# A change to a kernel

A Trainium2 kernel in raw Bass. Each change is traced through the code before it is run; then its result is given, and at the end why.

## The inputs

From the reference program:

~~~python
D_MODEL = 1024
BATCH = 1
SEQ = 1024
DEPTH = 1
DEC_BATCH = 1
DEC_SEQ = 32
PAST_LEN = 512
CHUNK = 64
D_PLE = 256
D_MIX = D_MODEL
D_A = D_MIX // 4
H_A = 4
GMLP_CHUNK = 128
D_B = D_MIX // 4
CONV_W = 3
D_C = D_MIX // 2
H_C = 4
DV_C = D_C // H_C
DK_C = DV_C // 2
GATE_RANK = 16
GATE_TAU = 16.0
D_FF = 2816
EPS = 1e-6
SPLIT_SIZES = (D_A, D_A, D_B, D_B, D_B, H_C * DK_C, H_C * DK_C, D_C, D_C, GATE_RANK)
P_TOT = sum(SPLIT_SIZES)
SPLIT_IDX = tuple(int(s) for s in np.cumsum(SPLIT_SIZES)[:-1])
kernel_name = "hybrid_streaming_gmlp_conv_gla_step"
_drawn_inputs = setup_inputs
def setup_inputs(seed: int = 0) -> dict:
    key = jax.random.key(seed)
    ks = jax.random.split(key, 32)
    def nrm(k, shape, scale=1.0):
        return jax.random.normal(k, shape, jnp.float32) * scale
    def gain(k, shape):
        return 1.0 + 0.05 * jax.random.normal(k, shape, jnp.float32)
    return {
        "x_prompt": nrm(ks[0], (BATCH, SEQ, D_MODEL)),
        "x_sample": nrm(ks[1], (DEC_BATCH, DEC_SEQ, D_MODEL)),
        "p_prompt": nrm(ks[2], (DEPTH, BATCH, SEQ, D_PLE)),
        "p_sample": nrm(ks[3], (DEPTH, DEC_BATCH, DEC_SEQ, D_PLE)),
        "state_conv": nrm(ks[4], (DEPTH, DEC_BATCH, CONV_W - 1, D_B)),
        "state_gla": nrm(ks[5], (DEPTH, DEC_BATCH, H_C, DK_C, DV_C), 0.5),
        "norm_ffn1": gain(ks[6], (DEPTH, D_MODEL)),
        "w_ffn1_gate": nrm(ks[7], (DEPTH, D_MODEL, D_FF), D_MODEL ** -0.5),
        "w_ffn1_up": nrm(ks[8], (DEPTH, D_MODEL, D_FF), D_MODEL ** -0.5),
        "w_ffn1_down": nrm(ks[9], (DEPTH, D_FF, D_MODEL), D_FF ** -0.5),
        "norm_mix": gain(ks[10], (DEPTH, D_MODEL)),
        "w_in": nrm(ks[11], (DEPTH, D_MODEL, P_TOT), D_MODEL ** -0.5),
        "w_s": nrm(ks[12], (DEPTH, H_A, GMLP_CHUNK, GMLP_CHUNK), GMLP_CHUNK ** -0.5),
        "b_s": 1.0 + 0.01 * jax.random.normal(ks[13], (DEPTH, H_A, GMLP_CHUNK), jnp.float32),
        "conv_w": nrm(ks[14], (DEPTH, CONV_W, D_B), CONV_W ** -0.5),
        "w_gate2": nrm(ks[15], (DEPTH, GATE_RANK, H_C * DK_C), GATE_RANK ** -0.5),
        "b_gate2": nrm(ks[16], (DEPTH, H_C * DK_C), 0.1),
        "gla_norm": gain(ks[17], (DEPTH, D_C)),
        "w_o": nrm(ks[18], (DEPTH, D_MIX, D_MODEL), D_MIX ** -0.5),
        "norm_ffn2": gain(ks[19], (DEPTH, D_MODEL)),
        "w_ffn2_gate": nrm(ks[20], (DEPTH, D_MODEL, D_FF), D_MODEL ** -0.5),
        "w_ffn2_up": nrm(ks[21], (DEPTH, D_MODEL, D_FF), D_MODEL ** -0.5),
        "w_ffn2_down": nrm(ks[22], (DEPTH, D_FF, D_MODEL), D_FF ** -0.5),
        "norm_ple": gain(ks[23], (DEPTH, D_MODEL)),
        "w_ple_gate": nrm(ks[24], (DEPTH, D_MODEL, D_MODEL), D_MODEL ** -0.5),
        "w_ple_proj": nrm(ks[25], (DEPTH, D_PLE, D_MODEL), D_PLE ** -0.5),
        "final_norm": gain(ks[26], (D_MODEL,)),
    }
def setup_inputs(seed=0):
    import zlib
    import numpy as np
    out = dict(_drawn_inputs(seed))
    spreads = {}
    factors = {'b_s': 8.0, 'gla_norm': 3.966, 'norm_ffn2': 3.879, 'norm_ple': 8.0}
    for name, (base, spread) in spreads.items():
        noise = np.random.default_rng([zlib.crc32(name.encode()), seed]).standard_normal(out[name].shape)
        drawn = base * np.exp(spread * noise) if base else spread * noise
        out[name] = __import__('jax').numpy.asarray(drawn.astype(out[name].dtype))
    for name, factor in factors.items():
        out[name] = (out[name] * factor).astype(out[name].dtype)
    return out
~~~

## The kernel

This version passes the check below. Parts that the changes do not touch are left out, as marked.

~~~python
from contextlib import ExitStack
import concourse.bass as bass
from concourse import mybir
P = 128
F32 = mybir.dt.float32
F32R = mybir.dt.float32r
ALU = mybir.AluOpType
ACT = mybir.ActivationFunctionType
def hybrid_trunk(nc, a, o):
    (y_prompt, y_sample, conv_prompt, gla_prompt, conv_sample, gla_sample, v_sample) = o
    depth, batch, seq, d_ple = a["p_prompt"].shape
    _, dec_batch, dec, d = a["x_sample"].shape[0:1] + a["x_sample"].shape[0:1] + a["x_sample"].shape[1:]
    assert depth == 1 and batch == 1 and dec_batch == 1
    ff = a["w_ffn1_gate"].shape[2]
    T = seq + dec
    KT = d // P
    FT = ff // P
    NB = 3
    TB = T // NB
    assert TB * NB == T and TB <= 512 and FT % 2 == 0
    NTILE = seq // P
    heads, dk, dv = a["state_gla"].shape[2:]
# ... lines 23 to 29 left out
    assert dec <= L and 2 * dk == P and dv == P and d_a == 2 * P
# ... lines 31 to 37 left out
    assert FT % 2 == 0 and KT % 2 == 0 and TQ * 4 == T and 2 * TQ == HT
# ... lines 39 to 46 left out
    assert UNITS % 2 == 0 and UP_UNITS % 2 == 0 and CHUNKS[-1][1] - CHUNKS[-1][0] < KP
    SET_A, SET_B = 0, 1
# ... lines 49 to 101 left out
    order = [(idx, m) for m in range(KP - 1) for idx in (0, 1, 2)]
    order += [(0, KP - 1)] + [(3, m) for m in range(KP)] + [(1, KP - 1), (2, KP - 1)]
    order += [(4, m) for m in range(KP)] + [(5, m) for m in range(KP)]
    for n, key in enumerate(order):
        X_OP_AT[1][key] = 5 * KP + 2 + n + 1
    for m in range(KP):
        X_OP_AT[1][6, m] = 11 * KP + 3
    def t3_at(f, m, late=False):
        if f == 0:
            return m + 1
        if m < KP - 1:
            return KP + (KP - 1) * late + m + 1
        return KP + 2 * (KP - 1) + late + 1
    ctx = ExitStack()
    with ctx:
        base = (nc.sbuf_base + 63) // 64 * 64
        top = [base]
        def at(name, shape, dt=F32, offset=None):
            n = 4
            for s in shape[1:]:
                n *= s
            if offset is None:
# ... lines 124 to 130 stand in the diff
        eps = at("eps", [P, 1])
# ... lines 132 to 137 stand in the diff
        late = x
        SLOT = 2 * KP * HT * 4
        OPS = top[0]
# ... lines 141 to 147 stand in the diff
        SLOT_OF = ((0, 1, 2, 3, 4, 5, 6), (4, 5, 6, 0, 2, 1, 3))
        HOLE = SLOT // 2 - HT * 4
        wpair = [at(f"wpair{b}", [P, KT, 2 * P], F32, STAGE + b * 2 * KT * P * 4) for b in range(2)]
        WOP = 2 * KP * P * 4
        wr_hi = [at(f"wr_hi{n}", [P, KP, P], F32R, RING + n * WOP) for n in range(NPROD)]
        wr_lo = [at(f"wr_lo{n}", [P, KP, P], F32R, RING + n * WOP + WOP // 2) for n in range(NPROD)]
        wr_raw = [at(f"wr_raw{n}", [P, KP, P], F32, RING + n * WOP + WOP // 2) for n in range(NPROD)]
        sr = at("sr", [P, 4, HT], F32, SPARE + P)
        hq = at("hq", [P, NPROD, HT], F32, x_at + KT // 2 * T * 4)
# ... lines 157 to 163 stand in the diff
        xin_s = at("xin_s", [P, d], F32, SPARE)
        x_scratch = at("x_scratch", [P, d], F32, SPARE + d * 4)
        assert NTILE * d * 4 <= 2 * SLOT and KP * T * 4 == SLOT
        xh = at("xh", [P, KT, T], F32R, OPS)
        xl = at("xl", [P, KT, T], F32R, OPS + 2 * SLOT)
        mix = at("mix", [P, 12, T], F32, OPS + 4 * SLOT)
        K_, KE, V_, VA, Q_ = 0, 2, 4, 8, 10
        top[0] = RING
        st_a = at("st_a", [P, 10, P])
        st_q = at("st_q", [P, heads, P])
        ke_n = at("ke_n", [P, 2, 2 * P])
        v_n = at("v_n", [P, D_C])
        a_t = at("a_t", [P, heads, P])
        va_n = at("va_n", [P, d_a])
        ws_t = at("ws_t", [P, heads, P])
        bias = at("bias", [P, NPAIR, P])
        s0 = at("s0", [P, NPAIR, P])
        s1 = at("s1", [P, NPAIR, P])
        s_in = at("s_in", [P, NPAIR, P])
        decay = at("decay", [P, NPAIR, 2 * NTILE + 1])
        w2 = at("w2", [P, 2 * P])
        ln = at("ln", [P, 16])
# ... lines 186 to 188 left out
        assert top[0] <= SPARE
# ... lines 190 to 195 left out
        assert RING + 6 * WOP + T * 4 <= SPARE + P
# ... lines 197 to 206 left out
        assert h32.manual_sbuf_range[1] <= OPS + 2 * SLOT + HOLE and top[0] <= OPS + 4 * SLOT
# ... lines 208 to 212 left out
        assert (NTILE + 1) * d_ple * 4 <= 3 * WOP and 2 * d * 4 <= 2 * WOP
        gl = mix[0:GL_ROWS, V_, :]
        gl_parts = at("gl_parts", [P, T], F32R, offset=st_a.manual_sbuf_range[0])[0:GL_ROWS]
        w2_parts = at("w2_parts", [P, 2 * P], F32R, offset=v_n.manual_sbuf_range[0])[0:GL_ROWS]
# ... lines 217 to 221 left out
        r_gate = at("r_gate", [P, T], offset=ke_n.manual_sbuf_range[0])
        assert ke_n.manual_sbuf_range[0] + T * 4 <= a_t.manual_sbuf_range[1] and 3 * ZW <= 4 * T
        ps = ctx.enter_context(nc.psum_tensor("ps", [P, 8, 512], F32))
        SETS = (0, 3)
# ... lines 226 to 259 left out
        ones_set = sem("ones_set")
# ... lines 261 to 277 left out
        inv_set = sem("inv_set")
# ... lines 279 to 333 left out
        oinv_set = sem("oinv_set")
# ... lines 335 to 410 left out
        r_sample = ps[:, SETS[SET_A], TB:TB + dec]
        r_sample_ffn = ps[:, 4, TB:TB + dec]
        def or_sample(h):
            return ps[:, SETS[g_r[1][0]], TB + h * dec:TB + (h + 1) * dec]
# ... lines 415 to 441 left out
        def rank_columns(b):
            return wst[b][:, :, 0:rank].unsqueeze(2).broadcast_to([P, KT, 3, rank])
# ... lines 444 to 463 left out
        assert n_rows <= 48
# ... lines 465 to 478 left out
        def _(sp):
# ... lines 480 to 572 left out
            for i, c in enumerate(tiles):
                load(u_va[0] + i, column_tile(a["w_in"], slice(c * P, c * P + P)))
                if i == 1:
# ... lines 576 to 582 left out
                    for h in range(heads):
                        sp.dma_start(bias[64 * (h % 2):64 * (h % 2) + 64, h // 2, :],
                                     a["b_s"][0, h:h + 1, :].broadcast_to([64, P])).then_inc(mix_in, 16)
# ... lines 586 to 622 left out
            for j in range(KT):
# ... lines 624 to 632 left out
                if j == 3:
                    sp.wait_ge(p_lo, NROUND)
                    sp.dma_start(g_final[:], a["final_norm"].rearrange("(o n) -> o n", o=1)
                                 .broadcast_to([P, d])).then_inc(gf_in, 16)
# ... lines 637 to 646 left out
        def _(pool):
# ... lines 648 to 653 left out
            def w_sums(u, i=0):
# ... lines 655 to 663 left out
                                   ).then_inc(s_sum, 1)
                pool.wait_ge(s_sum, nth(4, u, 1, i))
                pool.tensor_tensor(wr_raw[2][:, m], wr_raw[3][:, m], w_block(u, 1, 1, npair), ALU.subtract
                                   ).then_inc(s_sum, 1)
                if not first:
                    pool.wait_ge(prod, made(u - 1, 4, i))
                if u == UNITS:
                    pool.wait_ge(w_lo, u_wo[-1] + 1)
                pool.tensor_tensor(wr_raw[4][:, m], w_block(u, 1, 1, npair), w_block(u, 2, 1, npair),
                                   ALU.subtract).then_inc(s_sum, 1)
                if not first:
                    pool.wait_ge(prod, made(u - 1, 5, i))
                pool.wait_ge(s_sum, nth(4, u, 2, i))
                pool.tensor_tensor(wr_raw[5][:, m], w_block(u, 1, 2, npair), wr_raw[2][:, m], ALU.subtract
                                   ).then_inc(s_sum, 1)
            def ffn(f):
                u = UNITS * f
                if f == 0:
                    w_sums(u)
                w_sums(u + 1)
                with pool.Fori(0, PAIRS - 1) as i:
                    w_sums(u + 2, i)
# ... lines 686 to 694 stand in the diff
            pool.memset(reset[:], 1.0).then_inc(reset_set, 1)
            pool.wait_ge(reset_set, 1)
            pool.memset(reset[:].rearrange("p (b n) -> p b n", n=dec)[:, 0:T // dec:L // dec, 0:1], 0.0
                        ).then_inc(reset_set, 1)
            for m, big in ((keep_hi, 3e38), (keep_lo, -3e38)):
                pool.memset(m[:], big).then_inc(mask_set, 1)
            pool.wait_ge(mask_set, 2)
            for m in (keep_hi, keep_lo):
                pool.memset(m[0:L, L:P], 0.0).then_inc(mask_set, 1)
            pool.wait_ge(mask_set, 4)
            for m in (keep_hi, keep_lo):
                pool.affine_select(out=m[:], in_=m[:], compare_op=ALU.is_ge, fill=0.0, base=0,
                                   pattern=[[1, P]], channel_multiplier=-1).then_inc(mask_set, 1)
            pool.wait_ge(ws_landed, 16)
            pool.memset(ws_in[0:L, :, L:P], 0.0).then_inc(ws_masked, 1)
            pool.memset(ke_n[:], 0.0).then_inc(zeroed, 1)
            pool.memset(s0[:], 0.0).then_inc(zeroed, 1)
            for c in range(NPAIR):
                pool.wait_ge(e_pos, c + 1)
                pool.tensor_copy(decay[:, c, 0:2 * NTILE], mix[:, Q_ + c, L - 1:seq:L])
                pool.tensor_copy(decay[:, c, 2 * NTILE:2 * NTILE + 1], mix[:, Q_ + c, T - 1:T]
                                 ).then_inc(decay_set, 1)
# ... lines 717 to 774 left out
        def _(act):
            def split_hi(n, width=P):
# ... lines 777 to 783 left out
                if width == rank:
                    act.activation(rank_parts(b, 0), rank_columns(b), ACT.Copy).then_inc(w_hi, 1)
                else:
                    act.activation(wh[b][:], staged(n)[:], ACT.Copy).then_inc(w_hi, 1)
# ... lines 788 to 794 left out
            def x_copy(t):
                act.wait_ge(xt_full, t + 1)
                act.activation(x[:, :, rows_of(t)], x_ps(t)[:, :, 0:rows_of(t).stop - t * P], ACT.Copy
                               ).then_inc(xt_act, 1)
            def x_hi(norm, j):
                act.activation(xh_of(norm, j), x[:, j, :], ACT.Copy, scale=gain(norm, j)).then_inc(xg_hi, 1)
# ... lines 801 to 818 left out
            def norm_copies(norm):
                act.wait_ge(r_full, norm + 1)
                act.activation(r[:, 0:seq].rearrange("p (b n) -> p b n", b=2), ps[:, 6:8, :], ACT.Copy)
                act.activation(r[:, seq:T], r_sample if norm % 2 else r_sample_ffn, ACT.Copy
                               ).then_inc(r_set, 1)
            def w_op_hi(u, idx, i=0):
# ... lines 825 to 834 left out
                act.activation(wr_hi[idx][:, 0:npair], src, ACT.Copy).then_inc(wop_hi, 1)
            def x_part_hi(f, idx, m):
                k, t = {0: (1, 1), 1: (2, 1), 5: (2, 2)}[idx]
                act.activation(x_op_hi(f, idx)[:, m, :], x_block(k, t, m), ACT.Copy,
                               scale=gain(2 * f, 2 * m + k - 1)).then_inc(xop_hi, 1)
            def y12(f, m, idx):
                act.activation(x_op_raw(f, idx)[:, m, :], x_block(1, 2, m), ACT.Copy,
                               scale=gain(2 * f, 2 * m)).then_inc(y12_set, 1)
            def t1_hi(f, m, n):
                act.wait_ge(t1_raw, n)
                act.activation(x_op_hi(f, 3)[:, m, :], x_op_raw(f, 3)[:, m, :], ACT.Copy,
                               scale=gain(2 * f, 2 * m)).then_inc(xop_hi, 1)
            def t2_hi(f, m):
                act.wait_ge(t2_raw, KP * f + m + 1)
                act.activation(x_op_hi(f, 2)[:, m, :], x_op_raw(f, 2)[:, m, :], ACT.Copy
                               ).then_inc(xop_hi, 1)
            def t3_late_hi(m):
                act.wait_ge(t3_raw, t3_at(1, m, True))
                act.activation(x_op_hi(1, 4)[:, m, :], x_op_raw(1, 4)[:, m, :], ACT.Copy).then_inc(xop_hi, 1)
            def p_hi_round(g):
                w = min(4 * P, T - 4 * P * g)
                act.wait_ge(p_full, g + 1)
                act.activation(hp_hi[:, :, 4 * P * g:4 * P * g + w], p_ps(g)[:, :, 0:w], ACT.Copy).then_inc(p_hi, 1)
            def t4_hi(f):
                act.wait_ge(t4_raw, (KP + 1) * (f + 1))
                act.activation(x_op_hi(f, 6)[:], x_op_raw(f, 6)[:], ACT.Copy).then_inc(xop_hi, 1)
            def first_sum(u, idx, dst, i=0):
                act.wait_ge(prod, made(u, idx, i))
                act.activation(two(dst), product_of(u, idx), ACT.Copy).then_inc(act_rd, 1)
            def silu(q):
                act.activation(sr[:, q, :], sr[:, q, :], ACT.Silu).then_inc(silu_set, 1)
            def h_part_hi(u, n):
# ... lines 867 to 870 left out
                act.activation(x_op_hi(f, n)[:, 0:p1 - p0], x_op_raw(f, n)[:, KP - (p1 - p0):KP], ACT.Copy
# ... lines 872 to 961 left out
            def ffn_rest(f):
                up(f, 0)
                with act.Fori(0, PAIRS - 2) as i:
                    gate(f, 1, i)
                    up(f, 1, i)
                gate(f, PAIRS - 1)
                up(f, PAIRS - 1, last=True)
                for w in range(DOWN_UNITS):
                    down(f, w)
            def first_gate_end(f):
                u = UNITS * f
                norm_copies(2 * f)
                w_op_hi(u + 1, 0)
                w_op_hi(u + 1, 1)
                w_op_hi(u + 1, 3)
                w_op_hi(u + 1, 2)
                w_op_hi(u + 1, 4)
                act.wait_ge(g_set, 3 * PAIRS * f + 1)
                silu(0)
                w_op_hi(u + 1, 5)
                act.wait_ge(g_set, 3 * PAIRS * f + 2)
                silu(2)
# ... lines 984 to 989 stand in the diff
            x_square(2)
            x_copy(3)
            w_op_hi(0, 0)
            w_op_hi(0, 1)
            x_square(3)
            act.wait_ge(cols_set, 1)
            wait_copied(act, HALF_TILES)
            for m in range(KP):
                x_part_hi(0, 0, m)
            for m in range(KP):
                x_part_hi(0, 1, m)
            x_square(4)
            w_op_hi(0, 3)
            w_op_hi(0, 2)
            x_copy(5)
            x_square(5)
            w_op_hi(0, 4)
            x_copy(6)
            x_square(6)
            x_copy(7)
            x_square(7)
            x_square(8)
# ... lines 1012 to 1024 left out
            act.activation(x_op_hi(0, 4)[:], x_op_raw(0, 4)[:], ACT.Copy).then_inc(xop_hi, 1)
# ... lines 1026 to 1037 left out
            act.activation(w2_parts, w2[0:GL_ROWS, :], ACT.Copy).then_inc(w2_set, 1)
            act.wait_ge(free[g_gl[0]], released[g_gl[0]][g_gl[1]])
            act.activation(gl_parts, gl, ACT.Copy).then_inc(gl_set, 1)
# ... lines 1041 to 1064 left out
            def mixers(p, e, w=P):
# ... lines 1066 to 1073 left out
                for m in range(2):
                    last = act.activation(st_q[64 * m:64 * m + 64, m:heads:2, 0:w],
                                          mix[64 * m:64 * m + 64, Q_:Q_ + 2, bass.ds(t * P, w)], ACT.Copy)
# ... lines 1077 to 1080 left out
                act.activation(wh[n % 2][:], wst[n % 2][:], ACT.Copy).then_inc(w_hi, 1)
# ... lines 1082 to 1084 left out
                act.activation(v_n[0:w, :], ps[0:w, 3, :], ACT.Copy).then_inc(v_n_set, 1)
# ... lines 1086 to 1088 left out
                act.activation(mix[:, V_:V_ + heads, bass.ds(t * P, w)],
                               ps[:, 6, :].rearrange("p (h i) -> p h i", h=heads)[:, :, 0:w], ACT.Copy
# ... lines 1091 to 1104 left out
            def conv_first(c):
# ... lines 1106 to 1109 left out
                act.activation(cacc, zp[:, c, 0:ZW - 2], ACT.Copy, scale=cols[:, tap:tap + 1]
# ... lines 1111 to 1115 left out
            def y_part(k):
# ... lines 1117 to 1128 left out
                act.activation(xh[:, k, :], y_of(k), ACT.Copy).then_inc(y_hi, 1)
# ... lines 1130 to 1199 left out
            for j in range(KT):
                if j == 0:
# ... lines 1202 to 1204 left out
                    act.activation(wph[:, :, 0:P], wpst[:, :, 0:P], ACT.Copy).then_inc(wp_hi, 1)
# ... lines 1206 to 1209 left out
                if j == 0:
                    act.activation(wph[:, :, P:d], wpst[:, :, P:d], ACT.Copy).then_inc(wp_hi, 1)
# ... lines 1212 to 1247 left out
        @block.vector
        def _(dve):
            def split_lo(n, width=P):
                b = n % 2
                dve.wait_ge(w_hi, n + 1)
                if width == rank:
                    dve.tensor_tensor(rank_parts(b, 1), rank_columns(b), rank_parts(b, 0).bitcast(F32),
                                      ALU.subtract).then_inc(w_lo, 1)
                else:
                    dve.tensor_tensor(wl[b][:], staged(n)[:], wh[b][:].bitcast(F32), ALU.subtract
                                      ).then_inc(w_lo, 1)
            def x_lo(norm, j):
                dve.wait_ge(xg_hi, xg_before(norm) + j + 1)
                dve.scalar_tensor_tensor(xl_of(norm, j), x[:, j, :], gain(norm, j),
                                         xh_of(norm, j).bitcast(F32), ALU.mult, ALU.subtract
                                         ).then_inc(xg_lo, 1)
            def x_copy(t):
                dve.wait_ge(xt_full, t + 1)
                dve.tensor_copy(x[:, :, rows_of(t)], x_ps(t)[:, :, 0:rows_of(t).stop - t * P]
                                ).then_inc(xt_dve, 1)
            def finish_norm(norm):
                dve.wait_ge(rms_set, norm + 1)
# ... lines 1270 to 1275 stand in the diff
                    dve.wait_ge(sq_added, (KT - 1) * (norm - 1) + j - 1)
                dve.tensor_tensor(sum_of[norm][:], sum_of[norm][:], sq_of(norm, j)[:], ALU.add
                                  ).then_inc(sq_added, 1)
            def w_op_lo(u, idx, i=0):
                npair = pairs_of(u)
                m = slice(0, npair)
                dve.wait_ge(wop_hi, nth(NPROD, u, HI_AT[idx], i))
                if idx in (0, 1, 6):
                    n, k = {0: (1, 1), 1: (1, 2), 6: (2, 2)}[idx]
                    src = w_block(u, n, k, npair)
                else:
                    if idx in (2, 3):
                        dve.wait_ge(s_sum, nth(4, u, 4 if idx == 2 else 2, i))
                    src = wr_raw[idx][:, m]
                dve.tensor_tensor(wr_lo[idx][:, m], src, wr_hi[idx][:, m].bitcast(F32), ALU.subtract
                                  ).then_inc(wop_lo, 1)
            def w_sum(u, n):
                npair = pairs_of(u)
                m = slice(0, npair)
                wait_w_pair(dve, u)
                if n == 1:
                    dve.wait_ge(prod, made(u - 1, 3))
                    dve.tensor_tensor(wr_raw[3][:, m], w_block(u, 2, 1, npair), w_block(u, 2, 2, npair), ALU.add
                                      ).then_inc(s_sum, 1)
                elif n == 2:
                    dve.wait_ge(s_sum, nth(4, u, 1))
                    dve.tensor_tensor(wr_raw[2][:, m], wr_raw[3][:, m], w_block(u, 1, 1, npair), ALU.subtract
                                      ).then_inc(s_sum, 1)
                elif n == 3:
                    dve.wait_ge(prod, made(u - 1, 4))
                    dve.tensor_tensor(wr_raw[4][:, m], w_block(u, 1, 1, npair), w_block(u, 2, 1, npair),
                                      ALU.subtract).then_inc(s_sum, 1)
                else:
                    dve.wait_ge(prod, made(u - 1, 5))
                    dve.wait_ge(s_sum, nth(4, u, 2))
                    dve.tensor_tensor(wr_raw[5][:, m], w_block(u, 1, 2, npair), wr_raw[2][:, m], ALU.subtract
                                      ).then_inc(s_sum, 1)
            def x_part_lo(f, idx, m):
                k, t = {0: (1, 1), 1: (2, 1), 5: (2, 2)}[idx]
                dve.wait_ge(xop_hi, X_OP_AT[f][idx, m])
                dve.scalar_tensor_tensor(x_op_lo(f, idx)[:, m, :], x_block(k, t, m),
                                         gain(2 * f, 2 * m + k - 1), x_op_hi(f, idx)[:, m, :].bitcast(F32),
                                         ALU.mult, ALU.subtract).then_inc(xop_lo, 1)
            def t1_sum(f, m0, m1):
                dve.tensor_tensor(x_op_raw(f, 3)[:, m0:m1, :], x_block(1, 2)[:, m0:m1], x_block(1, 1)[:, m0:m1],
                                  ALU.subtract).then_inc(t1_raw, 1)
            def t3_sum(f, m):
                dve.wait_ge(y12_set, t3_at(f, m))
                dve.scalar_tensor_tensor(x_op_raw(f, 4 if f == 0 else 2)[:, m, :], x_block(2, 2, m),
                                         gain(2 * f, 2 * m + 1), x_op_raw(f, 2)[:, m, :],
                                         ALU.mult, ALU.subtract).then_inc(t3_raw, 1)
            def t3_late_sum(m):
                dve.wait_ge(y12_set, t3_at(1, m, True))
                dve.scalar_tensor_tensor(x_op_raw(1, 4)[:, m, :], x_block(2, 2, m), gain(2, 2 * m + 1),
                                         x_op_raw(1, 4)[:, m, :], ALU.mult, ALU.subtract).then_inc(t3_raw, 1)
# ... lines 1331 to 1335 left out
            def t2_lo(f, m):
                dve.wait_ge(xop_hi, X_OP_AT[f][2, m])
                dve.tensor_tensor(x_op_lo(f, 2)[:, m, :], x_op_raw(f, 2)[:, m, :],
                                  x_op_hi(f, 2)[:, m, :].bitcast(F32), ALU.subtract).then_inc(xop_lo, 1)
            def t1_lo(f, m):
                dve.wait_ge(xop_hi, X_OP_AT[f][3, m])
                dve.scalar_tensor_tensor(x_op_lo(f, 3)[:, m, :], x_op_raw(f, 3)[:, m, :], gain(2 * f, 2 * m),
                                         x_op_hi(f, 3)[:, m, :].bitcast(F32), ALU.mult, ALU.subtract
                                         ).then_inc(xop_lo, 1)
            def t3_late_lo(m):
                dve.wait_ge(xop_hi, X_OP_AT[1][4, m])
                dve.tensor_tensor(x_op_lo(1, 4)[:, m, :], x_op_raw(1, 4)[:, m, :],
                                  x_op_hi(1, 4)[:, m, :].bitcast(F32), ALU.subtract).then_inc(xop_lo, 1)
            def t4_sums(f):
                for m in range(KP):
                    dve.scalar_tensor_tensor(x_op_raw(f, 6)[:, m, :], x_block(2, 1, m), gain(2 * f, 2 * m + 1),
                                             x_op_hi(f, 2)[:, m, :].bitcast(F32), ALU.mult, ALU.subtract
# ... lines 1353 to 1355 left out
                dve.tensor_tensor(x_op_raw(f, 6)[:], x_op_raw(f, 6)[:], x_op_lo(f, 2)[:].bitcast(F32),
                                  ALU.subtract).then_inc(t4_raw, 1)
            def t4_lo(f):
                dve.wait_ge(xop_hi, X_OP_AT[f][6, 0])
                dve.tensor_tensor(x_op_lo(f, 6)[:], x_op_raw(f, 6)[:], x_op_hi(f, 6)[:].bitcast(F32),
                                  ALU.subtract).then_inc(xop_lo, 1)
# ... lines 1362 to 1381 left out
            def h_part_lo(u, n):
# ... lines 1383 to 1387 left out
                dve.tensor_tensor(x_op_lo(f, n)[:, low], x_op_raw(f, n)[:, low],
                                  x_op_hi(f, n)[:, 0:p1 - p0].bitcast(F32), ALU.subtract).then_inc(hop_lo, 1)
# ... lines 1390 to 1427 left out
            def h_sums(k, i=0):
                dve.wait_ge(h_set, 3 * k + 3 + 3 * i)
                dve.tensor_tensor(hq[:, 4, :], hq[:, 5, :], hq[:, 3, :], ALU.subtract).then_inc(t_set, 1)
                dve.wait_ge(t_set, 4 * k + 1 + 4 * i)
                dve.tensor_tensor(hq[:, 2, :], hq[:, 4, :], hq[:, 0, :], ALU.add).then_inc(t_set, 1)
                dve.tensor_tensor(hq[:, 3, :], hq[:, 3, :], hq[:, 0, :], ALU.subtract).then_inc(t_set, 1)
# ... lines 1434 to 1438 left out
            def h_last_sum(u, k, i=0):
                dve.wait_ge(dve_rd, drained(u, 4, i))
                dve.wait_ge(t_set, 4 * k + 2 + 4 * i)
                dve.tensor_tensor(hq[:, 6, :], hq[:, 1, :], hq[:, 2, :], ALU.subtract).then_inc(t_set, 1)
# ... lines 1443 to 1630 left out
            dve.tensor_tensor(x_op_lo(0, 4)[:], x_op_raw(0, 4)[:], x_op_hi(0, 4)[:].bitcast(F32), ALU.subtract
# ... lines 1632 to 1658 left out
            dve.tensor_tensor(w2_parts[rows_], w2[rows_, :], w2_parts[rows_].bitcast(F32), ALU.subtract
# ... lines 1660 to 1662 left out
            dve.tensor_tensor(gl_parts[rows_], gl[rows_], gl_parts[rows_].bitcast(F32), ALU.subtract
# ... lines 1664 to 1679 left out
            for c in range(NPAIR):
# ... lines 1681 to 1683 left out
                dve.tensor_tensor(mix[:, K_ + c, :], mix[:, K_ + c, :], mix[:, KE + c, :], ALU.subtract
# ... lines 1685 to 1696 left out
            for c in range(NPAIR):
# ... lines 1698 to 1703 left out
                dve.tensor_tensor(mix[:, KE + c, 0:seq].rearrange("p (b n) -> p b n", n=L),
                                  mix[:, K_ + c, 0:seq].rearrange("p (b n) -> p b n", n=L),
                                  decay[:, c, 0:2 * NTILE].unsqueeze(2).broadcast_to([P, 2 * NTILE, L]),
# ... lines 1707 to 1716 left out
            def mixers(p, e, w=P):
# ... lines 1718 to 1723 left out
                dve.tensor_tensor(wl[n % 2][:], wst[n % 2][:], wh[n % 2][:].bitcast(F32), ALU.subtract
# ... lines 1725 to 1745 left out
                dve.tensor_scalar(va_n[0:w, :], va, ln[0:w, 6:7], ln[0:w, 9:10], ALU.subtract, ALU.mult
# ... lines 1747 to 1750 left out
                dve.tensor_tensor(a_t[0:w, :, 0:w],
                                  ps[:, 5, :].rearrange("p (h i) -> p h i", h=heads)[0:w, :, 0:w],
                                  keep_hi[0:w, 0:w].unsqueeze(1).broadcast_to([w, heads, w]), ALU.min
                                  ).then_inc(a_bounded, 1)
                dve.wait_ge(a_bounded, t + 1)
                dve.tensor_tensor(a_t[0:w, :, 0:w], a_t[0:w, :, 0:w],
                                  keep_lo[0:w, 0:w].unsqueeze(1).broadcast_to([w, heads, w]), ALU.max
# ... lines 1758 to 1776 left out
                        last = dve.scalar_tensor_tensor(s0[:, c, :], s1[:, c, :],
                                                        decay[:, c, bass.ds(2 * t + 1, 1)],
                                                        ps[:, 7, 2 * P + c * P:3 * P + c * P],
                                                        ALU.mult, ALU.add)
                    last.then_inc(s0_set, 1)
                    dve.wait_ge(full[SET_A], g_big[0][1] + 1 + t)
                    dve.tensor_tensor(blocks(late[:, bass.ds(t, 1), :].rearrange("p a n -> p (a n)")),
                                      banks(SET_A), blocks(r[:]), ALU.mult).then_inc(free[SET_A], 1)
            dve.wait_ge(spilled, 16 * (KT + 1))
            dve.wait_ge(mix_in, 16 * N_MIX_IN)
            dve.wait_ge(mask_set, 6)
            over_token_tiles(dve, mixers)
            def scale_r(h):
                src = result(g_r[h])
                if h > 0:
                    dve.wait_ge(yc_set, h)
                else:
                    dve.wait_ge(o_full, NTILE + 1)
                dve.tensor_tensor(blocks(r_gate[:]), src, blocks(r[:]), ALU.mult
                                  ).then_inc(free[g_r[h][0]], 1)
            def o_invert():
                dve.wait_ge(orms_set, 1)
                by_head = [t[:].rearrange("p (h t) -> p h t", h=heads) for t in (ricol, rcol)]
# ... lines 1800 to 1805 stand in the diff
                dve.wait_ge(or_samples, 1)
                for h in range(heads):
                    o_ = mix[:, V_ + h, seq:T]
                    dve.scalar_tensor_tensor(o_, or_sample(h), o_gain(h), o_, ALU.mult, ALU.mult)
            def o_norm(h):
                dve.wait_ge(or_full, h + 1)
                o_ = mix[:, V_ + h, 0:seq].rearrange("p (b n) -> p b n", b=2)
                dve.scalar_tensor_tensor(o_, ps[:, 6:8, :], o_gain(h), o_, ALU.mult, ALU.mult
                                         ).then_inc(o_normed, 1)
            def conv(c):
                dve.wait_ge(conv_begun, c + 1)
                for m in range(1, 3):
                    if m > 1:
                        dve.wait_ge(conv_acc, 2 * c + m - 1)
                    tap = row_of["conv_w"] + 2 * m + c
                    dve.scalar_tensor_tensor(cacc, zp[:, c, m:m + ZW - 2], cols[:, tap:tap + 1], cacc,
                                             ALU.mult, ALU.add).then_inc(conv_acc, 1)
            def y_part(k):
                dve.wait_ge(y_hi, k + 1)
                dve.tensor_tensor(xl[:, k, :], y_of(k), xh[:, k, :].bitcast(F32), ALU.subtract
                                  ).then_inc(y_lo, 1)
            scale_r(0)
# ... lines 1828 to 1904 left out
            def p_lo_round(g):
# ... lines 1906 to 1908 left out
                dve.tensor_tensor(hp_lo[:, :, cs], p_ps(g)[:, :, 0:w], hp_hi[:, :, cs].bitcast(F32), ALU.subtract
                                  ).then_inc(p_lo, 1)
            def wp_part_lo(n, cs):
                dve.wait_ge(wp_hi, n + 1)
                dve.tensor_tensor(wpl[:, :, cs], wpst[:, :, cs], wph[:, :, cs].bitcast(F32), ALU.subtract
# ... lines 1914 to 1956 left out
            def y_inverse(t):
                rs = fin_row(t)
                dve.wait_ge(fin_root, t + 1)
                dve.reciprocal(ricol[rs, t:t + 1], rcol[rs, t:t + 1]).then_inc(fin_inv, 1)
            def y_rows(t):
# ... lines 1962 to 1965 left out
                dve.scalar_tensor_tensor(y_out(t)[rs].rearrange("p (b n) -> p b n", b=2), fin_ps(t)[rs],
                                         ricol[rs, t:t + 1], g_final[rs].rearrange("p (b n) -> p b n", b=2),
# ... lines 1968 to 1981 left out
        def _(pe):
# ... lines 1983 to 1990 left out
                        last = pe.matmul(out(blk), w_, x_[:, blk * TB:blk * TB + TB],
                                         start=start and w_ is w_hi_ and x_ is x_hi_,
                                         stop=stop and w_ is w_lo_)
                return last
            def project(n, s, ready=None, hooks={}, norm=1, tell_used=False):
                pe.wait_ge(w_lo, n + 1)
                b = n % 2
                for k in range(KT):
                    if ready is not None:
                        pe.wait_ge(ready[0], ready[1] + k + 1)
                    last = three_passes(lambda blk: ps[:, SETS[s] + blk, 0:TB], wh[b][:, k, :], wl[b][:, k, :],
                                        xh_of(norm, k), xl_of(norm, k), range(NB), k == 0, k == KT - 1)
                    if k == KT - 1:
                        last.then_inc(full[s], 1)
                    elif tell_used:
                        last.then_inc(xh_used, 1)
                    if k in hooks:
                        hooks[k]()
            def sums(column_sums, rows_sem, rows_val, signal, c0=0, bank=6):
                pe.wait_ge(rows_sem, rows_val)
                for t in range(NTILE + 1):
                    w = P if t < NTILE else dec
# ... lines 2013 to 2031 stand in the diff
                npair = pairs_of(u)
                out = bank_of(u, idx)
                xh_, xl_ = x_op_hi(f, idx), x_op_lo(f, idx)
                pe.wait_ge(wop_lo, nth(NPROD, u, LO_AT[idx], i))
                for m in range(npair):
                    if ready:
                        pe.wait_ge(xop_lo, X_OP_AT[f][idx, m])
                    for w_, x_, n in ((wr_hi, xh_, m), (wr_hi, xl_, KP - npair + m), (wr_lo, xh_, m)):
                        for h in range(2):
                            last = pe.matmul(ps[:, out + h, 0:TQ], w_[idx][:, m, :],
                                             x_[:, n, h * TQ:h * TQ + TQ],
                                             start=idx in (0, 1, 3) and m == 0 and w_ is wr_hi and x_ is xh_,
                                             stop=m == npair - 1 and w_ is wr_lo,
                                             skip_group_check=idx not in (0, 1, 3))
                    if m == npair - 1:
                        last.then_inc(prod, 1)
                    if m in beside:
                        beside[m]()
            def up_unit(u, i=0):
                v = up_before(u)
                f = u // UNITS
                local = u % UNITS
# ... lines 2054 to 2103 left out
                    up_unit(u + 3, i)
                up_unit(u + UP_UNITS - 2)
                up_unit(u + UP_UNITS - 1)
                for w in range(DOWN_UNITS):
                    down_unit(f, w)
            def x_tile(t):
                pe.wait_ge(x_in[t], 16)
                if t == 6:
                    pe.wait_ge(cols_set, 2)
                earlier = [u for u in range(t) if X_BANKS[u] == X_BANKS[t]]
                if earlier:
                    wait_copied(pe, earlier[-1] + 1)
                w = P if t < NTILE else dec
                src = xin[:, t, :] if t < NTILE else xin_s[0:dec, :]
                for j in range(KT):
                    last = pe.transpose(x_ps(t)[:, j, 0:w], src[:, j * P:j * P + P], ident[0:w, 0:w])
                last.then_inc(xt_full, 1)
            def rows_as_columns(n):
                if n == n_rows:
                    pe.wait_ge(small_in, 16 * (len(ROWS) - 1))
                    pe.wait_ge(cols_set, 1)
                pe.transpose(ps[:, 7, 0:n], rows[0:n, :], ident[0:n, 0:n]).then_inc(rows_t, 1)
# ... lines 2126 to 2132 stand in the diff
            for t in range(1, HALF_TILES):
                x_tile(t)
            wait_copied(pe, HALF_TILES)
            ffn(0)
            def project_rank(n, s):
                pe.wait_ge(w_lo, n + 1)
                for k in range(KT):
                    pe.wait_ge(xg_lo, xg_before(1) + k + 1)
                    for x_ in (xh, xl):
                        for blk in range(NB):
                            last = pe.matmul(ps[0:GL_ROWS, SETS[s] + blk, 0:TB], wh[n % 2][:, k, 0:GL_ROWS],
                                             x_[:, k, blk * TB:blk * TB + TB],
                                             start=k == 0 and x_ is xh, stop=k == KT - 1 and x_ is xl)
                    if k == KT - 1:
                        last.then_inc(full[s], 1)
            wait_free(*g_gl)
            project_rank(u_gl, SET_A)
            wait_free(*g_va[0])
            project(u_va[0], SET_B, hooks={1: lambda: norm_sums(1), 4: lambda: norm_spread(1)})
            wait_free(*g_va[1])
            def gate_z(c):
                s, use = g_z[c]
# ... lines 2155 to 2164 left out
            for h in range(heads):
                last = pe.transpose(ps[:, 6, h * P:h * P + P], ws_in[:, h, :], ident[:])
# ... lines 2167 to 2171 left out
            def mixers(p, e, w=P):
# ... lines 2173 to 2200 left out
                for c in range(2):
                    pe.transpose(ps[0:w, 4, c * P:c * P + P], stat[:, KE + c, :], ident[:])
                for c in range(2):
                    pe.transpose(ps[0:w, 4, 2 * P + c * P:3 * P + c * P], stat[:, VA + c, :], ident[:])
                for h in range(heads):
                    if first and h == heads - 1:
                        pe.wait_ge(free[SET_A], released[SET_A][g_qkv[7][1]])
                    last = pe.transpose(ps[0:w, 3, h * P:h * P + P], stat[:, V_ + h, :], ident[:])
# ... lines 2209 to 2215 left out
                def beside(ks):
                    for k in ks:
                        last = three_passes(lambda blk: ps[:, blk, 0:TB], wh[b][:, k, :], wl[b][:, k, :],
# ... lines 2219 to 2238 left out
                                     start=True, stop=True)
                last.then_inc(gm_full, 1)
                beside((3, 4, 5))
                pe.wait_ge(a_masked, t + 1)
                pe.wait_ge(s1_set, t + (0 if sample else 1))
                if not first:
                    pe.wait_ge(o_set, t)
                for h in range(heads):
                    pe.matmul(ps[:, 6, h * P:h * P + w], v_n[0:w, h * P:h * P + P], a_t[0:w, h, 0:w],
                              start=h == 0, stop=False)
                for c in range(NPAIR):
                    for m in range(nblk):
                        state = s_in if sample else (s0, s1)[m]
                        bw = w // nblk
                        last = pe.matmul(of_pair(6, c, m * bw, bw), state[:, c, :],
                                         st_q[:, 2 * c:2 * c + 2, m * bw:m * bw + bw],
                                         start=False, stop=c == NPAIR - 1 and m == nblk - 1)
                last.then_inc(o_full, 1)
                beside((6, 7))
            over_token_tiles(pe, mixers)
            def o_sums(h):
                if h == 0:
# ... lines 2261 to 2274 stand in the diff
                       {0: lambda: (o_spread_samples(), o_spread(0)), 3: lambda: o_spread(1),
                        6: lambda: o_spread(2)},
                       {2: lambda: o_spread(3)}]
            for done_with_bank in (gm_set, va_n_set, a_bounded):
                pe.wait_ge(done_with_bank, NTILE + 1)
            for h in range(1, heads):
                wait_free(*g_r[h])
                project(u_r[h], g_r[h][0], hooks=r_hooks[h - 1], tell_used=h == heads - 1)
            for j in range(KT):
                wait_free(*g_wo[j])
                project(u_wo[j], g_wo[j][0], (y_lo, 0) if j == 0 else None, tell_used=j == KT - 1)
            ffn(1)
            def p_round(g):
                if g == 0:
                    pe.wait_ge(p_in, 48)
                elif g == 1:
                    pe.wait_ge(dve_rd, drained(2 * UNITS - 1, 7))
                else:
                    pe.wait_ge(p_lo, 1)
                for t in range(4 * g, min(4 * g + 4, NTILE + 1)):
                    w = P if t < NTILE else dec
                    for c in range(2):
                        last = pe.transpose(p_ps(g)[:, c, t % 4 * P:t % 4 * P + w],
                                            pnat[0:w, t, c * P:c * P + P], ident[0:w, 0:w])
# ... lines 2299 to 2320 left out
            def out_tile(t):
# ... lines 2322 to 2325 left out
                for j in range(KT):
                    last = pe.transpose(fin_ps(t)[:, j // 4, j % 4 * P:j % 4 * P + P], x[:, j, t0:t0 + P],
                                        ident[:])
# ... lines 2329 to 2332 left out
            for blk in range(NB):
                for k in range(KT):
# ... lines 2335 to 2337 left out
                    last = three_passes(lambda blk: ps[:, 2 * blk, 0:TB], wh[n % 2][:, k, :], wl[n % 2][:, k, :],
# ... lines 2339 to 2370 left out
    heads, dk, dv = inputs["state_gla"].shape[2:]
# ... lines 2372 to 2379 left out
~~~

## The check

Each version is built for the chip and then run in the instruction-level simulator with its race detector on. The run must end, and the outputs must be finite and agree with the reference within bounds. A version can fail by a data race, a semaphore race, a deadlock, NaN or inf, wrong values, a read of memory that it has not written, or a refusal by the build. The simulator fills memory that was never written with NaN and refuses most reads of bytes that still belong to an earlier tile.

## Change 1, to the kernel above

~~~diff
--- before.py
+++ after.py
@@ -124,7 +124,7 @@
                 offset = top[0]
                 top[0] += (n + 31) // 32 * 32
             return nc.alloc_sbuf_tensor_at(name, shape, dt, offset=offset)
-        ident = at("ident", [P, P])
+        ident_0 = at("ident_0", [P, P])
         ones = at("ones", [P, P])
         rows = at("rows", [P, P])
         cols = at("cols", [P, 48])
@@ -132,6 +132,10 @@
         ss = at("ss", [P, NTILE + 1])
         rcol = at("rcol", [P, heads * (NTILE + 1)])
         ricol = at("ricol", [P, heads * (NTILE + 1)])
+        ri_hi = at("ri_hi", [P, heads * (NTILE + 1)], F32R)
+        ri_lo = at("ri_lo", [P, heads * (NTILE + 1)], F32R)
+        ident_r = at("ident_r", [P, P], F32R, offset=ident_0.manual_sbuf_range[0])
+        ident = ident_r[:].bitcast(F32)
         r = at("r", [P, T])
         x_at = top[0]
         x = at("x", [P, KT, T])
@@ -141,7 +145,7 @@
         STAGE = OPS + NPROD * SLOT
         RING = STAGE + 4 * KT * P * 4
         SPARE = RING + NPROD * 2 * KP * P * 4
-        assert SPARE + 2 * KT * P * 4 + 1152 <= nc.sbuf_usable_end, (SPARE, nc.sbuf_usable_end)
+        assert SPARE + 2 * KT * P * 4 + 384 <= nc.sbuf_usable_end, (SPARE, nc.sbuf_usable_end)
         op_hi = [at(f"op_hi{s}", [P, KP, HT], F32R, OPS + s * SLOT) for s in range(NPROD)]
         op_lo = [at(f"op_lo{s}", [P, KP, HT], F32R, OPS + s * SLOT + SLOT // 2) for s in range(NPROD)]
         op_raw = [at(f"op_raw{s}", [P, KP, HT], F32, OPS + s * SLOT + SLOT // 2) for s in range(NPROD)]
@@ -157,7 +161,7 @@
         assert NPROD * HT <= KT // 2 * T
         wst = [at(f"wst{b}", [P, KT, P], F32, STAGE + b * KT * P * 4) for b in range(2)]
         wh = [at(f"wh{b}", [P, KT, P], F32R, STAGE + (2 + b) * KT * P * 4) for b in range(2)]
-        wl = [at(f"wl{b}", [P, KT, P], F32R, SPARE + 1152 + b * KT * P * 4) for b in range(2)]
+        wl = [at(f"wl{b}", [P, KT, P], F32R, SPARE + 384 + b * KT * P * 4) for b in range(2)]
         wst_o = [at(f"wst_o{b}", [P, KT, P], F32, RING + (4 + b) * WOP) for b in range(2)]
         assert KT * P * 4 == WOP
         xin = at("xin", [P, NTILE, d], F32, OPS + 5 * SLOT)
@@ -686,9 +690,10 @@
                     w_sums(u + 3, i)
             pool.memset(ones[:], 1.0).then_inc(ones_set, 1)
             pool.memset(eps[:], EPS).then_inc(ones_set, 1)
-            pool.memset(ident[:], 0.0).then_inc(ones_set, 1)
+            pool.memset(ident_0[:], 0.0).then_inc(ones_set, 1)
             pool.wait_ge(ones_set, 3)
-            pool.affine_select(out=ident[:], in_=ident[:], compare_op=ALU.not_equal, fill=1.0, base=0,
+            pool.memset(ricol[:], 1.0).then_inc(ones_set, 1)
+            pool.affine_select(out=ident_0[:], in_=ident_0[:], compare_op=ALU.not_equal, fill=1.0, base=0,
                                pattern=[[-1, P]], channel_multiplier=1).then_inc(ones_set, 1)
             ffn(0)
             pool.wait_ge(rs_cols, 1)
@@ -984,6 +989,8 @@
                 w_op_hi(u + 1, 6)
                 act.wait_ge(g_set, 3 * PAIRS * f + 3)
                 silu(1)
+            act.wait_ge(ones_set, 5)
+            act.activation(ident_r[:], ident_0[:], ACT.Copy).then_inc(ones_set, 1)
             x_square(0)
             x_copy(1)
             x_square(1)
@@ -1270,6 +1277,11 @@
                 dve.reciprocal(ricol[:, 0:NTILE], rcol[:, 0:NTILE])
                 dve.reciprocal(ricol[0:dec, NTILE:NTILE + 1], rcol[0:dec, NTILE:NTILE + 1]
                                ).then_inc(inv_set, 1)
+                dve.wait_ge(inv_set, 3 * norm + 1)
+                dve.tensor_copy(ri_hi[:, 0:NTILE + 1], ricol[:, 0:NTILE + 1]).then_inc(inv_set, 1)
+                dve.wait_ge(inv_set, 3 * norm + 2)
+                dve.tensor_tensor(ri_lo[:, 0:NTILE + 1], ricol[:, 0:NTILE + 1],
+                                  ri_hi[:, 0:NTILE + 1].bitcast(F32), ALU.subtract).then_inc(inv_set, 1)
             def add_square(norm, j):
                 dve.wait_ge(sq_set, KT * (norm - 1) + j + 1)
                 if j > 1:
@@ -1800,6 +1812,10 @@
                 dve.reciprocal(by_head[0][:, :, 0:NTILE], by_head[1][:, :, 0:NTILE])
                 dve.reciprocal(by_head[0][0:dec, :, NTILE], by_head[1][0:dec, :, NTILE]
                                ).then_inc(oinv_set, 1)
+                dve.wait_ge(oinv_set, 1)
+                dve.tensor_copy(ri_hi[:], ricol[:]).then_inc(oinv_set, 1)
+                dve.wait_ge(oinv_set, 2)
+                dve.tensor_tensor(ri_lo[:], ricol[:], ri_hi[:].bitcast(F32), ALU.subtract).then_inc(oinv_set, 1)
             def o_gain(h):
                 return cols[:, row_of["gla_norm"] + h:row_of["gla_norm"] + h + 1]
             def o_norm_samples():
@@ -2013,19 +2029,20 @@
                     last = pe.matmul(ps[0:w, bank, c0 + t:c0 + t + 1], column_sums[:, t * P:t * P + w],
                                      ones[:, 0:1], start=True, stop=True)
                 last.then_inc(signal, 1)
-            def across(out, inv, c):
+            def across(out, c):
                 w = out.shape[1]
-                return pe.matmul(out, inv[0:w, c:c + 1].broadcast_to([w, P]), ident[0:w, 0:w],
-                                 start=True, stop=True)
+                pe.matmul(out, ri_hi[0:w, c:c + 1].broadcast_to([w, P]), ident_r[0:w, 0:w], start=True, stop=False)
+                return pe.matmul(out, ri_lo[0:w, c:c + 1].broadcast_to([w, P]), ident_r[0:w, 0:w],
+                                 start=False, stop=True)
             def spread(c0, signal):
                 for t in range(NTILE):
-                    last = across(ps[:, 6 + t // 4, t % 4 * P:t % 4 * P + P], ricol, c0 + t)
+                    last = across(ps[:, 6 + t // 4, t % 4 * P:t % 4 * P + P], c0 + t)
                 last.then_inc(signal, 1)
             def norm_sums(norm):
                 sums(sum_of[norm], sq_added, (KT - 1) * norm, rs_cols, bank=sums_bank(norm))
             def norm_spread(norm):
-                pe.wait_ge(inv_set, norm + 1)
-                across(r_sample if norm % 2 else r_sample_ffn, ricol, NTILE)
+                pe.wait_ge(inv_set, 3 * norm + 3)
+                across(r_sample if norm % 2 else r_sample_ffn, NTILE)
                 spread(0, r_full)
             def product(u, idx, i=0, ready=False, beside={}):
                 f = u // UNITS
@@ -2126,7 +2143,7 @@
             pe.wait_ge(ones_set, 1)
             for _ in range(7):
                 pe.matmul(ps[:, 7, 0:P], ones[:], ones[:], start=True, stop=True)
-            pe.wait_ge(ones_set, 4)
+            pe.wait_ge(ones_set, 6)
             x_tile(0)
             pe.wait_ge(gain_in, 16)
             rows_as_columns(KT)
@@ -2261,14 +2278,14 @@
                     pe.wait_ge(o_set, NTILE + 1)
                 sums(osq, osq_set, h + 1, os_cols, h * (NTILE + 1))
             def o_spread(h):
-                pe.wait_ge(oinv_set, 1)
+                pe.wait_ge(oinv_set, 3)
                 if h > 0:
                     pe.wait_ge(o_normed, h)
                 spread(h * (NTILE + 1), or_full)
             def o_spread_samples():
-                pe.wait_ge(oinv_set, 1)
+                pe.wait_ge(oinv_set, 3)
                 for h in range(heads):
-                    last = across(or_sample(h), ricol, h * (NTILE + 1) + NTILE)
+                    last = across(or_sample(h), h * (NTILE + 1) + NTILE)
                 last.then_inc(or_samples, 1)
             r_hooks = [{1: lambda: o_sums(0), 2: lambda: o_sums(1), 4: lambda: o_sums(2),
                         5: lambda: o_sums(3)},
~~~

### Trace

1. The diff, hunk by hunk.
 - Allocation: `ident` becomes `ident_0` (F32). `ri_hi` and `ri_lo` are new, F32R, [128, 36]. `ident_r` (F32R) lies over `ident_0`. The name `ident` is now `ident_r[:].bitcast(F32)`.
 - The space assert and the `wl` offset go from SPARE + 1152 to SPARE + 384.
 - Pool: `memset(ricol[:], 1.0)` with an increment of `ones_set`; the affine_select works on `ident_0`.
 - ScalarE: a wait for `ones_set` 5, then a Copy of `ident_0` into `ident_r`, which increments `ones_set`.
 - `finish_norm`: two VectorE operations writing `ri_hi` and `ri_lo`, two more `inv_set` increments.
 - `o_invert`: the same with `oinv_set`.
 - PE: `across` becomes two F32R matmuls. Waits become `3 * norm + 3`, `oinv_set` 3 and `ones_set` 6.

2. Space in bytes above `base`, with KP = 4, HT = 528, T = 1056, heads = 4, NPROD = 7. ident, ones and rows take 1536; cols 192; eps 32; ss 64; rcol and ricol 320; r 4224; x 33792. OPS was at 40160. Seven slots of 16896 are 118272, so STAGE is 158432; 16384 more gives RING 174816; 28672 more gives SPARE 203488.
 The old end was 203488 + 8192 + 1152 = 212832. The new tensors add 160 + 160 = 320, so SPARE is 203808 and the end is 203808 + 8192 + 384 = 212384. The total falls by 448, so the assert that held before still holds. The shift of 320 is a multiple of 64, so alignment is kept.

3. Does moving `wl` make it meet new bytes? `sr` is at SPARE + 128 with four rows of 2112 bytes: [128, 2240), [2240, 4352), [4352, 6464), [6464, 8576). Old `wl[0]` was [1152, 5248) and `wl[1]` [5248, 9344). New `wl[0]` is [384, 4480) and `wl[1]` [4480, 8576).
 Before, row 0 met wl[0], row 1 wl[0], row 2 both, row 3 wl[1]. After, the pairs are the same. `xin_s` [0, 4096) still meets wl[0]. `x_scratch` [4096, 8192) met both before and meets both now.
 The range ending at `RING + 6 * WOP + T * 4` ends at SPARE - 4096 + 4224 = SPARE + 128, below 384. The sequence starting at `top[0] = RING` is bounded by `assert top[0] <= SPARE`. Whether a tensor in the omitted allocation lines used SPARE + 384 to 1152 cannot be read; the printed tensors show none beyond `sr`, `xin_s` and `x_scratch`.

4. `ones_set`, by value. Pool increments for ones, eps and `ident_0`: 3. It waits for 3, so the zero memset has landed before the affine_select reads and writes `ident_0`. The ricol memset and affine_select add two: 5. Those two touch different buffers, so they need no order between them.
 ScalarE waits for 5, which needs both. Its Copy raises 6, and PE waits for 6. Can another increment meet 5 or 6? Pool makes exactly five here, and the sixth is only possible after them. Closed.
 Can this hang? Pool does these before `ffn(0)` and waits on nothing from ScalarE or PE. ScalarE's wait stands before `x_square(0)`, while PE's `x_tile(0)` waits on ScalarE. No cycle in the printed lines.

5. The identity. The Copy has input and output over exactly the same bytes, element for element, on one engine; 0 and 1 are exact in F32R. Every PE transpose comes after `pe.wait_ge(ones_set, 6)`, beginning with `x_tile(0)`. The seven warm-up matmuls before it read only `ones`. `ident[0:w, 0:w]` and `ident[:]` index an access pattern, which is allowed. Transposes still see F32 data with an F32 identity.

6. Is `ricol` fully written before the copies read it? The reciprocals write columns 0 to 7 on all partitions, and column 8 only on partitions 0 to 31. `ri_hi[:, 0:9]` reads column 8 on partitions 32 to 127 too; these hold the memset's 1.0. In `o_invert` the copy reads all 36 columns; columns 8, 17, 26 and 35 on the upper partitions are also the memset's. So there is no NaN.
 Is the memset ordered before VectorE's first reciprocal? That reciprocal follows `dve.wait_ge(rms_set, norm + 1)`. The line raising `rms_set` is not printed; the norm's square sums on ScalarE and the transposes on PE come after waits on 5 and 6, and either chain covers the memset.

7. VectorE's own read after write. The Trainium skill on the Vector engine says the flush after an operation does not make a following read safe without a semaphore. Here the second reciprocal raises `inv_set`, and `wait_ge(inv_set, 3 * norm + 1)` follows; then `3 * norm + 2` before the subtract. The first reciprocal carries no increment, but that engine is a strict FIFO queue and it is earlier than the one that signals.
 Values: norm 0 gives 1, 2, 3; norm 1 gives 4, 5, 6; norm 3 gives 10, 11, 12. PE waits for 3, 6 and 12. For `oinv_set` the values are 1, 2, 3, and both PE waits are 3. All agree.

8. Can `ri_hi` be overwritten while PE still reads it? For norm 1, VectorE waits for `rms_set`, which depends on `norm_sums(1)`; PE issues that after `norm_spread(0)`, and matmuls complete in program order. `o_invert` needs `o_sums`, issued after `norm_spread(1)`. Norm 2's sums follow every `o_spread`, since `ffn(1)` comes after the r projections. `y_inverse` writes `ricol`, which PE no longer reads. Closed.

9. The matmuls. Both operands are F32R in SBUF, w partitions each, w = 128 or 32; the output is fp32 PSUM, 128 partitions by w columns. F32R tensors are written by Copy, `tensor_copy` and `tensor_tensor` with F32R outputs; Copy and `tensor_tensor` also write `wh` and `wl`. The stationary operand has step 0 over 128 columns, as the F32 one had. The Trainium skill states no limit against step 0 for F32R, so that is an unproven point.

10. Accumulation. The first matmul has `start=True, stop=False` and the second `start=False, stop=True` to the same columns, back to back. The skill's PSUM page says `first_mm` clears the bits of the whole bank and sets those of the written columns, so the second adds. A later `across` in the same bank clears bits of finished columns only, not data.
 Does the sample spread break an open group? The old single matmul also had `start=True` in the same places, so the clearing is unchanged; the added matmul clears nothing. In `project(u_va[0], SET_B)` the open banks are 3 to 5 while `r_sample` is in bank 0 and the spread in 6 and 7.

11. Values: `ri_hi + ri_lo` carries the reciprocal in two rounded parts, multiplied by exact ones and zeros, so each output is the sum of two terms. The residual is far below what the same split gives in the projections.

12. Weighing. Counters, coverage and buffer reuse close. The riskiest new access is the read of `ricol` column 8 above partition 31, closed by `pool.memset(ricol[:], 1.0)`. What remains is the step-0 F32R stationary operand and unseen allocations near SPARE + 384. The forecast is a pass.

Verdict before the run: it passes the check (chance of passing: 80 in 100).

### Result

The version passed the check. It also gave the right result on a Trainium2 chip.

## Why change 1 passed

A near version read memory that it had not written, or went out of bounds:

~~~text
RuntimeError: Attempt to read data for sbuf tensor ident_49 (id: 6) accessed memory that's potentially conflicting with
  - ident_r_59 (line 126, 
~~~

From that version to this one:

~~~diff
--- before.py
+++ after.py
@@ -125,5 +125,5 @@
                 top[0] += (n + 31) // 32 * 32
             return nc.alloc_sbuf_tensor_at(name, shape, dt, offset=offset)
-        ident = at("ident", [P, P])
+        ident_0 = at("ident_0", [P, P])
         ones = at("ones", [P, P])
         rows = at("rows", [P, P])
@@ -135,5 +135,6 @@
         ri_hi = at("ri_hi", [P, heads * (NTILE + 1)], F32R)
         ri_lo = at("ri_lo", [P, heads * (NTILE + 1)], F32R)
-        ident_r = at("ident_r", [P, P], F32R, offset=ident.manual_sbuf_range[0])
+        ident_r = at("ident_r", [P, P], F32R, offset=ident_0.manual_sbuf_range[0])
+        ident = ident_r[:].bitcast(F32)
         r = at("r", [P, T])
         x_at = top[0]
@@ -690,8 +691,8 @@
             pool.memset(ones[:], 1.0).then_inc(ones_set, 1)
             pool.memset(eps[:], EPS).then_inc(ones_set, 1)
-            pool.memset(ident[:], 0.0).then_inc(ones_set, 1)
+            pool.memset(ident_0[:], 0.0).then_inc(ones_set, 1)
             pool.wait_ge(ones_set, 3)
             pool.memset(ricol[:], 1.0).then_inc(ones_set, 1)
-            pool.affine_select(out=ident[:], in_=ident[:], compare_op=ALU.not_equal, fill=1.0, base=0,
+            pool.affine_select(out=ident_0[:], in_=ident_0[:], compare_op=ALU.not_equal, fill=1.0, base=0,
                                pattern=[[-1, P]], channel_multiplier=1).then_inc(ones_set, 1)
             ffn(0)
@@ -990,5 +991,5 @@
                 silu(1)
             act.wait_ge(ones_set, 5)
-            act.activation(ident_r[:], ident[:], ACT.Copy).then_inc(ones_set, 1)
+            act.activation(ident_r[:], ident_0[:], ACT.Copy).then_inc(ones_set, 1)
             x_square(0)
             x_copy(1)
~~~

The easiest place to break was the identity, whose bytes now have two tensors over them: `ident_0` (F32) and `ident_r` (F32R, `offset=ident_0.manual_sbuf_range[0]`). ScalarE's `act.activation(ident_r[:], ident_0[:], ACT.Copy)` makes `ident_r` the last writer, so a later read must go through that tensor. The line that keeps it right is `ident = ident_r[:].bitcast(F32)`: every transpose that names `ident` reads `ident_r`'s bytes under `ident_r`. Pool's memset and affine_select, and the Copy's input, use `ident_0`, all before that write. `pe.wait_ge(ones_set, 6)` puts the transposes after the Copy.

The near version kept one F32 tensor `ident` for both roles. After the Copy, a read of `ident` was refused: "sbuf tensor ident_49" conflicts with "ident_r_59". The reading instruction is not named; likely a PE transpose, the first being in `x_tile(0)`. The values were in place either way.

The deciding rule comes from the message, with the check's words on bytes that belong to an earlier tile: the simulator refuses most reads of bytes last written through one tensor when they are read through another placed over them.

The other risk, `ri_hi` reading `ricol` column 8 above partition 31, is covered by `pool.memset(ricol[:], 1.0)`.

The trace in hindsight. Step 5 stood at the deciding place. It closed on order and exact values and on `ident` being "an access pattern, which is allowed"; it never asked under which tensor's name the bytes are read, the one thing that separates the two versions. Step 12 named another access, `ricol` column 8, as the riskiest; that reason is sound.

Step 8's "Norm 2's sums follow every `o_spread`" is supported by the printed order; its account of `y_inverse` rests on left-out uses.

The byte sums of step 2 recount: 203488, 212832, 212384. The semaphore values of steps 4 and 7 recount, but step 7's list leaves out norm 2, which gives 7, 8 and 9 with a PE wait for 9.

Step 3 rested on left-out allocations, step 6 on the unprinted `rms_set` line. The pass, in simulator and on chip, settles the step-0 F32R stationary operand of step 9 for this kernel.

To carry over. When a change lays a second tensor over the bytes of an existing one and writes through it, check that every later read goes through the tensor written last, for instance by a bitcast view of it, as well as that the order and values are right.
